# A change to a kernel

A Trainium2 kernel in Tile. Each change is traced through the code before it is run; then its result is given, and at the end why.

## The inputs

From the reference program:

~~~python
D_MODEL = 1024
BATCH = 1
SEQ = 256
DEPTH = 2
CHUNK = 64
Q_BLOCK = 128
N_A_LAYERS = DEPTH // 2
N_B_LAYERS = DEPTH - N_A_LAYERS
RWKV_HEAD = 64
RWKV_HEADS = D_MODEL // RWKV_HEAD
DECAY_LORA = 64
ICLR_LORA = 64
GATE_LORA = 160
LNX_EPS = 64e-5
MLA_HEADS = 16
QK_NOPE = 64
QK_ROPE = 32
V_HEAD = 64
Q_LORA = 384
KV_LORA = 256
ROPE_THETA = 10000.0
NEG_INF = -1e30
D_FF = 2816
CONV_W = 3
NORM_EPS = 1e-6
ROPE_THETA_2 = 500000.0
ROPE_FRACTION = 4
N_MIXERS = 2
DIFF_HEAD_DIM = 64
DIFF_HEADS = D_MODEL // (2 * DIFF_HEAD_DIM)
DIFF_V_DIM = 2 * DIFF_HEAD_DIM
DSA_HEAD_DIM = 64
DSA_HEADS = D_MODEL // DSA_HEAD_DIM
DSA_Q_RANK = D_MODEL // 4
IDX_HEADS = 8
IDX_DIM = 64
TOPK_MAX = 256
D_FF_2 = 4 * D_MODEL
N_DIFF_LAYERS = (DEPTH + 1) // 2
N_DSA_LAYERS = DEPTH // 2
_drawn_inputs = setup_inputs
def setup_inputs(seed=0):
    out = dict(first_inputs(seed))
    for name, value in second_inputs(seed + 1).items():
        if name != "x":
            out[name + "_2"] = value
    return out
def setup_inputs(seed=0):
    import zlib
    import numpy as np
    out = dict(_drawn_inputs(seed))
    spreads = {}
    factors = {'ffn_conv_b': 4.873,
     'a_w1': 6.473,
     'a_w2': 6.807,
     'norm_mix_2': 4.338,
     'norm_mlp_2': 3.507,
     'diff_q_norm_2': 8.0,
     'diff_k_norm_2': 8.0,
     'diff_lam_q1_2': 4.913,
     'diff_lam_k1_2': 8.0,
     'diff_subln_2': 5.899,
     'dsa_cq_norm_2': 7.153,
     'dsa_q_norm_2': 8.0,
     'dsa_k_norm_2': 8.0}
    for name, (base, spread) in spreads.items():
        noise = np.random.default_rng([zlib.crc32(name.encode()), seed]).standard_normal(out[name].shape)
        drawn = base * np.exp(spread * noise) if base else spread * noise
        out[name] = __import__('jax').numpy.asarray(drawn.astype(out[name].dtype))
    for name, factor in factors.items():
        out[name] = (out[name] * factor).astype(out[name].dtype)
    return out
~~~

## The kernel

This version passes the check below. Parts that the changes do not touch are left out, as marked.

~~~python
import math
from contextlib import ExitStack
import numpy as np
import concourse.bass as bass
import concourse.tile as tile
from concourse import mybir
F32 = mybir.dt.float32
F32R = mybir.dt.float32r
I32 = mybir.dt.int32
AF = mybir.ActivationFunctionType
OP = mybir.AluOpType
AX = mybir.AxisListType
T = 256
D = 1024
F1 = 2816
F2 = 4096
EPS = 1e-6
SLOTS = 45
class Feeder:
    def __init__(self, k, plan, raw_ahead=8, split_ahead=6):
        self.k, self.plan = k, plan
        self.raw, self.parts = {}, {}
        self.n_dma = self.n_split = self.n_used = 0
        self.raw_ahead, self.split_ahead = raw_ahead, split_ahead
        self.cap = len(plan)
        self.lo_pool = False
    def prime(self):
        self._dma_to(self.raw_ahead)
    def _dma_to(self, n):
        k = self.k
        while self.n_dma < min(n, len(self.plan)):
            i = self.n_dma
            (nk, w), pieces = self.plan[i]
            t = k.slot([128, nk, w])
            for c0, c1, src in pieces:
                k.nc.sync.dma_start(t[:, :, c0:c1], src)
            self.raw[i] = t
            self.n_dma += 1
    def _split_to(self, n):
        k = self.k
        while self.n_split < min(n, len(self.plan)):
            i = self.n_split
            shape = [128, *self.plan[i][0]]
            self._dma_to(i + 1)
            raw = self.raw.pop(i)
            hi, lo = k.slot(shape, F32R), k.slot(shape, F32R)
            k.nc.scalar.activation(hi, raw, AF.Copy)
            (k.nc.gpsimd if self.lo_pool else k.nc.vector).tensor_tensor(lo, raw, hi, op=OP.subtract)
            self.parts[i] = (hi, lo)
            self.n_split += 1
            self._dma_to(i + 1 + self.raw_ahead)
    def get(self):
# ... lines 53 to 55 left out
        return self.parts.pop(i)
# ... lines 57 to 61 left out
def plan_b(w, rows, cols, width=512, rk=2):
    out = []
    for c0 in range(0, cols, width):
        for kt in range(0, rows // 128, rk):
            out.append(unit(w, kt * 128, min(rk, rows // 128 - kt), c0, width))
# ... lines 67 to 69 left out
class K:
    def __init__(self, ctx, tc):
# ... lines 72 to 78 left out
        self.bg = []
        self.stage = "s"
    def name(self, s):
        self.uid += 1
        return f"{self.stage}_{s}_{self.uid}"
    def slot(self, shape, dt=F32, tag="s4"):
        return self.slots.tile(shape, dt, name=self.name("slot"), tag=tag)
# ... lines 86 to 107 left out
    def sumsq(self, parts, n):
        nc = self.nc
        ss = self.sm(len(parts))
        for i, p in enumerate(parts):
# ... lines 112 to 139 left out
    def feat_tiles(self, nkt=8):
        g = (nkt + 3) // 4
        return ([self.slot([128, 4, T], F32R) for _ in range(g)],
                [self.slot([128, 4, T], F32R) for _ in range(g)])
# ... lines 144 to 148 left out
    def gemm_b(self, *args, **kw):
        for _ in self.gemm_b_steps(*args, **kw):
            pass
    def gemm_b_steps(self, nkt, widths, lhs, done, rk=2, tail=0, head=0, before_b1=None):
        W = self.W
        for h, width in enumerate(widths):
            ps = [self.acc()[:, :width], self.acc()[:, :width]]
            steps = [(k0, min(rk, nkt - k0)) for k0 in range(0, nkt, rk)]
            def mms(b, chunk, kt0, n):
                hi, lo = chunk
                for i in range(n):
                    kt = kt0 + i
                    lh, ll = lhs(kt, b)
                    self.mm3(ps[b], lh, ll, hi[:, i, :], lo[:, i, :], kt == 0, kt == nkt - 1)
                if kt0 + n == nkt:
                    done(h, b, ps[b])
            nh = min(head, len(steps)) if h == 0 else 0
            nt = min(tail, len(steps) - nh) if h == len(widths) - 1 else 0
            if nh:
                ch = []
                for s in steps[:nh]:
                    ch.append(W.get())
                    mms(0, ch[-1], *s)
                    yield
                if before_b1:
                    before_b1()
                for c, s in zip(ch, steps[:nh]):
                    mms(1, c, *s)
                    yield
                W.advance()
            elif h == 0 and before_b1:
                before_b1()
            for s in steps[nh:len(steps) - nt]:
                c = W.get()
                for b in (0, 1):
                    mms(b, c, *s)
                W.advance()
                yield
            if nt:
                ch = []
                for s in steps[len(steps) - nt:]:
                    ch.append(W.get())
                    mms(0, ch[-1], *s)
                    yield
                for c, s in zip(ch, steps[len(steps) - nt:]):
                    mms(1, c, *s)
                    yield
                W.advance()
    def tick(self, n=1):
        while n and self.bg:
            try:
                next(self.bg[0])
                n -= 1
            except StopIteration:
                self.bg.pop(0)
    def drain(self):
        while self.bg:
            self.tick()
    def weave(self, gens, every=1, n=1):
        gens, i = list(gens), 0
        while gens:
            for g in list(gens):
                try:
                    next(g)
                except StopIteration:
                    gens.remove(g)
            i += 1
            if i % every == 0:
                self.tick(n)
    def load_x(self, src):
        self.x = []
        for b in range(2):
            t = self.consts.tile([128, D], F32, name=f"x{b}")
            self.nc.scalar.dma_start(t, src[b * 128:(b + 1) * 128, :])
            self.x.append(t)
# ... lines 224 to 238 left out
    class PostNorm:
        def __init__(self, k, g):
            self.k, self.g = k, g
            self.ss = [k.sm(2, tag="pss", bufs=4) for _ in range(2)]
            self.t = [k.slot([128, D]) for _ in range(2)]
        def half(self, h, b, m):
            k = self.k
            k.sq_part(m, self.ss[b][:, h:h + 1], D)
            c = slice(h * 512, (h + 1) * 512)
            k.nc.vector.tensor_tensor(self.t[b][:, c], m, self.g[:, c], op=OP.mult)
            if h == 1:
                r = k.rstd(self.ss[b])
                for c in (slice(0, 512), slice(512, D)):
                    k.nc.vector.scalar_tensor_tensor(k.x[b][:, c], self.t[b][:, c], r, k.x[b][:, c],
                                                     op0=OP.mult, op1=OP.add)
    class Add:
        def __init__(self, k):
            self.k = k
        def half(self, h, b, m):
            c = slice(h * 512, (h + 1) * 512)
            self.k.nc.vector.tensor_tensor(self.k.x[b][:, c], m, self.k.x[b][:, c], op=OP.add)
    def load_rows_t(self, pieces, name):
        nc = self.nc
        n = sum(r for _, r in pieces)
# ... lines 263 to 272 left out
    def conv_consts(self, l):
        nf = F1 // 128
        rows = [(self.a["ffn_conv_w"][l, j].rearrange("(f p) -> f p", p=128), nf) for j in range(3)]
        rows.append((self.a["ffn_conv_b"][l].rearrange("(f p) -> f p", p=128), nf))
        return self.load_rows_t(rows, f"conv{l}").rearrange("p (j f) -> p j f", j=4)
    def hid_tiles(self, nf):
        n = (nf + 3) // 4
        return ([self.slot([128, 4, T], F32R) for _ in range(n)],
                [self.slot([128, 4, T], F32R) for _ in range(n)])
    def gemm_a(self, hi, lo, out):
        wt = [self.W.get() for _ in range(2)]
        for j in range(2):
            c = slice(j * 128, (j + 1) * 128)
            o = out[:, j * T:(j + 1) * T]
# ... lines 287 to 290 left out
    def conv_ffn_in(self, l, hi, lo, cw):
# ... lines 292 to 294 left out
        for p in range(nf // 2):
# ... lines 296 to 298 left out
            box = self.slot([128, 2, 512])
            gc, hd = box[:, 0], box[:, 1]
            for j in range(2):
                f = 2 * p + j
                o = j * T
                nc.scalar.activation(gc[:, o:o + T], pg[:, o:o + T], AF.Identity, scale=cw[:, 2, f:f + 1],
                                     bias=cw[:, 3, f:f + 1])
                for s in (1, 2):
                    nc.vector.scalar_tensor_tensor(gc[:, o + s:o + T], pg[:, o:o + T - s], cw[:, 2 - s, f:f + 1],
                                                   gc[:, o + s:o + T], op0=OP.mult, op1=OP.add)
# ... lines 309 to 318 left out
    def mlp_in(self, hi, lo):
# ... lines 320 to 322 left out
        for p in range(nf // 2):
            pu = self.acc()
            self.gemm_a(hi, lo, pu)
            box = self.slot([128, 2, 512])
            u, hd = box[:, 0], box[:, 1]
# ... lines 328 to 336 left out
    def hid_lhs(self, H):
        HH, HL = H
# ... lines 339 to 352 left out
    def ffn(self, l, tail=4):
# ... lines 354 to 360 left out
        H = self.conv_ffn_in(l, hi, lo, cw)
        pn = self.PostNorm(self, g3)
        ps = {}
        self.gemm_b(F1 // 128, [512, 512], self.hid_lhs(H), pn.half, tail=tail)
    def mlp(self, i, tail=4):
# ... lines 366 to 370 left out
        H = self.mlp_in(hi, lo)
        self.gemm_b(F2 // 128, [512, 512], self.hid_lhs(H), self.Add(self).half, tail=tail)
    def rope_setup(self):
# ... lines 374 to 381 left out
        box = self.slot([128, 8, 48])
        ang, n, r, inv = (box[:, i].rearrange("p (b f) -> p b f", b=2) for i in range(4))
        pos = box[:, 4, :4].rearrange("p (k b) -> p k b", k=2)
# ... lines 385 to 463 left out
    def attend(self, b, score, V, scale, sel, OH, OL):
# ... lines 465 to 478 left out
        def part2(pr, e):
# ... lines 480 to 484 left out
            if pr[0] % 8 == 5:
                g = pr[0] // 8
                pv = po[g].rearrange("p (k t) -> p k t", k=4)
                h = OH[g][:, :, b * 128:(b + 1) * 128]
                nc.scalar.activation(h, pv, AF.Copy)
                nc.vector.tensor_tensor(OL[g][:, :, b * 128:(b + 1) * 128], pv, h, op=OP.subtract)
        return self.lagged(pairs, part1, part2)
    @staticmethod
    def lagged(items, part1, part2, lag=2):
        st = []
        for it in items:
            st.append((it, part1(it)))
# ... lines 497 to 500 left out
    def feat_lhs(self, H, L):
        return lambda kt, b: (H[kt // 4][:, kt % 4, b * 128:(b + 1) * 128],
                              L[kt // 4][:, kt % 4, b * 128:(b + 1) * 128])
    def plan_mla(self):
        A = self.a
# ... lines 506 to 508 left out
    def mla(self):
# ... lines 510 to 532 left out
        def lat_norm(b, ps, n, g, nk, hi, lo):
# ... lines 534 to 537 left out
            later.append(lambda: self.transpose_split(c, hi, lo, b, range(nk)))
# ... lines 539 to 546 left out
        self.gemm_b(8, [288], self.feat_lhs(KH, KL), kv_done, rk=3)
        self.gemm_b(8, [384], self.feat_lhs(QH, QL), q_done)
        for f in later:
            f()
        V = [self.slot([128, D]) for _ in range(2)]
        KF = [[self.slot([128, 8, 96]) for _ in range(2)] for _ in range(2)]
        QF = [[self.slot([128, 8, 96]) for _ in range(2)] for _ in range(2)]
        KT = [self.slot([128, 4, T]) for _ in range(4)]
        QT = [self.slot([128, 4, T]) for _ in range(4)]
# ... lines 556 to 566 left out
        def up_done(h, b, ps):
# ... lines 568 to 573 left out
            later.append(lambda: to_feature(KF, KT, h, b))
        self.gemm_b(2, [512] * 4, self.feat_lhs(CH, CL), up_done)
        def qu_done(h, b, ps):
# ... lines 577 to 580 left out
            later.append(lambda: to_feature(QF, QT, h, b))
            later.pop(0)()
        self.gemm_b(3, [384] * 4, self.feat_lhs(DH, DL), qu_done)
        for f in later:
            f()
        OH, OL = self.feat_tiles()
# ... lines 587 to 589 left out
        for b in range(2):
            self.attend(b, score, lambda kb, hd: V[kb][:, hd * 64:hd * 64 + 64], 96.0 ** -0.5, None, OH, OL)
        pn = self.PostNorm(self, self.bcast(A["norm_g"][1, 1], D))
        self.gemm_b(8, [512, 512], self.feat_lhs(OH, OL), pn.half, tail=2)
    class QK:
        def __init__(self, k, g):
# ... lines 596 to 611 left out
            self.T = [k.slot([128, 4, T]) for _ in range(2)]
# ... lines 613 to 627 left out
        def flip(self, h, b):
# ... lines 629 to 633 left out
            o = self.T[h][:, :, b * 128:(b + 1) * 128]
# ... lines 635 to 639 left out
        def head(self, hd, lo, hi):
            return self.T[hd // 8][(hd % 2) * 64:(hd % 2) * 64 + 64, hd // 2 % 4, lo:hi]
    def plan_diff(self):
        return plan_b(self.a["diff_w_in_2"][0], D, 3 * D) + plan_b(self.a["diff_w_out_2"][0], D, D)
    def diff(self):
# ... lines 645 to 667 left out
        V = [self.slot([128, D]) for _ in range(2)]
        def done(h, b, ps):
# ... lines 670 to 675 left out
        self.gemm_b(8, [512] * 6, self.feat_lhs(hi, lo), done)
        OH, OL = self.feat_tiles()
        for b in range(2):
# ... lines 679 to 681 left out
            def part1(j):
                es, rs = [], []
                for c in range(2):
                    ps = self.tp()
                    for i in range(2):
                        hd = 2 * (2 * j + i) + c
                        nc.tensor.matmul(ps[:, i * 256:i * 256 + nk], Q.head(hd, b * 128, b * 128 + 128),
                                         Kk.head(hd, 0, nk), start=True, stop=True)
# ... lines 690 to 692 left out
                    es.append(e)
                    rs.append(r)
# ... lines 695 to 700 left out
            def part2(j, a):
# ... lines 702 to 708 left out
                if j % 2 == 1:
# ... lines 710 to 717 left out
                    for i in range(4):
                        c = slice(i * 128, i * 128 + 128)
# ... lines 720 to 723 left out
            for q in range(2):
                self.transpose_split(so[q], OH[q:q + 1], OL[q:q + 1], b, range(4))
        self.gemm_b(8, [512, 512], self.feat_lhs(OH, OL), self.Add(self).half, tail=2)
    def plan_dsa(self):
        w = self.a["dsa_w_in_2"][0]
        out = []
        for kt in range(0, 8, 2):
            r = w[kt * 128:(kt + 2) * 128].rearrange("(k p) n -> p k n", p=128)
            out.append(((2, 328), [(0, 256, r[:, :, :256]), (256, 328, r[:, :, 2304:2376])]))
# ... lines 733 to 735 left out
    def dsa(self):
# ... lines 737 to 746 left out
        V = [self.slot([128, D]) for _ in range(2)]
        IQ = self.slot([128, 4, T])
        IK = self.slot([128, 2, 2, T])[:, 0]
        wi = [self.sm(8, tag="w_idx", bufs=2) for _ in range(2)]
# ... lines 751 to 753 left out
        def first(h, b, ps):
# ... lines 755 to 771 left out
            later.append(flip)
        self.gemm_b(8, [328], self.feat_lhs(hi, lo), first)
# ... lines 774 to 777 left out
        self.gemm_b(8, [512, 512], self.feat_lhs(hi, lo), k_done)
# ... lines 779 to 787 left out
        self.gemm_b(2, [512], self.feat_lhs(CH, CL), iq_done)
# ... lines 789 to 792 left out
        self.gemm_b(2, [512, 512], self.feat_lhs(CH, CL), q_done)
# ... lines 794 to 799 left out
        for b in range(2):
            nk = 128 * (b + 1)
            box = self.slot([128, 4, 256])
            sc, wk, md = box[:, 0, :nk], box[:, 1, :nk], box[:, 2, :nk]
            for j, (i, s) in enumerate(((0, 0), (0, 1), (1, 0), (1, 1))):
                ps = self.tp()
                rows = slice(64 * s, 64 * s + 64)
# ... lines 807 to 821 left out
            for rnd in range(8):
                nc.vector.max(m8, cur)
                nc.vector.match_replace(wk, m8, cur, -3.2e38)
                cur = wk
            nc.vector.tensor_scalar(md, wk, -3.2e38, -1e30, op0=OP.not_equal, op1=OP.mult)
            sel.append(md)
# ... lines 828 to 832 left out
        self.gemm_b(8, [512, 512], self.feat_lhs(hi, lo), v_done)
        OH, OL = self.feat_tiles()
        def score(hd, b, o, nk):
            nc.tensor.matmul(o, Q.head(hd, b * 128, b * 128 + 128), Kk.head(hd, 0, nk), start=True, stop=True)
        for b in range(2):
            self.attend(b, score, lambda kb, hd: V[kb][:, hd * 64:hd * 64 + 64], 0.125, sel[b], OH, OL)
        self.gemm_b(8, [512, 512], self.feat_lhs(OH, OL), self.Add(self).half, tail=2)
# ... lines 840 to 844 left out
    def rwkv_consts(self):
# ... lines 846 to 849 left out
        self.S0 = [self.slot([128, 2, 4, 128])[:, 0] for _ in range(1)]
        box = self.slot([128, 8, 128])
        self.S0.append(box[:, :4, :])
        for t in self.S0:
            nc.gpsimd.memset(t, 0.0)
        t = box[:, 4]
# ... lines 856 to 859 left out
        f = box[:, 5].rearrange("p (b n) -> p b n", b=2)
# ... lines 861 to 864 left out
        m = box[:, 6:8].rearrange("p a (m n) -> p (a m) n", m=2)
# ... lines 866 to 869 left out
        m = cp.tile([128, 32], F32, name="tri32")
        for q in range(4):
            p = slice(32 * q, 32 * q + 32)
            nc.vector.tensor_scalar(m[p], jp[p, p], 0.0, None, op0=OP.is_gt)
        self.tri32 = m
        pi = cp.tile([128, 1], I32, name="part_i")
        nc.gpsimd.iota(pi, pattern=[[1, 1]], base=0, channel_multiplier=1)
        nc.vector.tensor_scalar(pi, pi, 16, None, op0=OP.bitwise_and)
        eo = cp.tile([128, 2], F32, name="even_odd")
        nc.vector.tensor_copy(eo[:, 1:2], pi)
        nc.vector.tensor_scalar(eo[:, 1:2], eo[:, 1:2], 1.0 / 16.0, None, op0=OP.mult)
        nc.vector.tensor_scalar(eo[:, 0:1], eo[:, 1:2], -1.0, 1.0, op0=OP.mult, op1=OP.add)
        self.even, self.odd = eo[:, 0:1], eo[:, 1:2]
    def rwkv(self):
        nc, W, A = self.nc, self.W, self.a
        g0 = self.bcast(A["norm_g"][0, 0], D)
        mu = self.load_rows_t([(A["a_mu"][0].rearrange("i (k p) -> (i k) p", p=128), 48)], "mu")
        mu = mu.rearrange("p (i k) -> p i k", i=6)
        ahead = W.raw_ahead, W.split_ahead
        W.raw_ahead, W.split_ahead = 5, 3
        W.lo_pool = True
        W.prime()
        w1 = self.slot([128, 8, 128])
        nc.sync.dma_start(w1[:, :, :64], A["a_w1"][0].rearrange("(k p) n -> p k n", p=128))
        nc.sync.dma_start(w1[:, :, 64:], A["a_a1"][0].rearrange("(k p) n -> p k n", p=128))
        lora2 = {}
        for n in ("w", "a"):
            t = self.slot([128, D])
            nc.sync.dma_start(t[:64], A[f"a_{n}2"][0])
            nc.sync.dma_start(t[64:65], A[f"a_{n}0"])
            lora2[n] = t
        self.rwkv_consts()
        hf = [self.slot([128, 4, T]) for _ in range(2)]
        for b in range(2):
            h = self.pre_norm(b, g0)
            for g in range(2):
                p = self.tp()
                for i in range(4):
                    kt = 4 * g + i
                    nc.tensor.transpose(p[:, i * 128:(i + 1) * 128], h[:, kt * 128:(kt + 1) * 128], self.ident)
                nc.scalar.activation(hf[g][:, :, b * 128:(b + 1) * 128], p.rearrange("p (k t) -> p k t", k=4),
                                     AF.Copy)
        xx = [self.slot([128, 4, T]) for _ in range(2)]
# ... lines 913 to 920 stand in the diff
                                               op0=OP.mult, op1=OP.add)
            return t
        def split(t):
            hi = [self.slot([128, 4, T], F32R) for _ in range(2)]
            lo = [self.slot([128, 4, T], F32R) for _ in range(2)]
            for g in range(2):
                nc.scalar.activation(hi[g], t[g], AF.Copy)
                nc.vector.tensor_tensor(lo[g], t[g], hi[g], op=OP.subtract)
            return hi, lo
        raw = {}
        def project(n, parts):
# ... lines 932 to 938 stand in the diff
                p = self.tp()
                for kt in range(8):
                    nc.tensor.matmul(p[:64, :T], w1[:, kt, 64 * i:64 * i + 64], x[kt // 4][:, kt % 4], start=kt == 0,
                                     stop=kt == 7)
                    if kt % 4 == 3:
                        yield
                nc.scalar.activation(hid[:64, i], p[:64, :T], AF.Copy if i else AF.Tanh)
            nc.vector.memset(hid[64:65, 0:2], 1.0)
        def gate_in(hid):
            g1 = [self.slot([128, 4, 160]) for _ in range(2)]
            for j in range(2):
                nc.sync.dma_start(g1[j], A["a_g1"][0, 512 * j:512 * (j + 1)].rearrange("(k p) n -> p k n", p=128))
            xg = shifted(5)
            yield
            pg = self.tp()
            for c0, c1 in ((0, 128), (128, 160)):
                o = pg[:c1 - c0, :T] if c0 == 0 else pg[:c1 - c0, T:]
                for kt in range(8):
                    nc.tensor.matmul(o, g1[kt // 4][:, kt % 4, c0:c1], xg[kt // 4][:, kt % 4], start=kt == 0,
                                     stop=kt == 7)
                    if kt % 4 == 3:
                        yield
            nc.scalar.activation(hid[:, 2], pg[:, :T], AF.Sigmoid)
# ... lines 962 to 979 stand in the diff
        nc.sync.dma_start(g2a, A["a_g2"][0, :128])
        nc.sync.dma_start(g2b[:32], A["a_g2"][0, 128:])
        self.rope_setup()
        OH, OL = self.feat_tiles()
# ... lines 984 to 1000 stand in the diff
        for i, n in enumerate(names):
            v = self.a[n].rearrange("a h n -> a (h n)") if n == "a_r_k" else self.a[n]
            v = v[0, 512 * H:512 * (H + 1)]
            self.nc.sync.dma_start(t[:, i], bass.AP(tensor=v.tensor, offset=v.offset, ap=[[0, 128], [1, 512]]))
        return [t[:, i:i + 1, :].to_broadcast([128, 2, 512]) for i in range(len(names))]
    def rwkv_decay(self, H, E, hid, lora2):
        nc = self.nc
        cols = slice(512 * H, 512 * (H + 1))
        sl = lambda: self.slot([128, 2, 512])
        SG, AA = sl(), sl()
        for i, (n, t) in enumerate((("w", SG), ("a", AA))):
            for b in range(2):
                p = self.acc()
                nc.tensor.matmul(p, hid[:65, i, b * 128:(b + 1) * 128], lora2[n][:65, cols], start=True, stop=True)
                nc.scalar.activation(t[:, b], p, AF.Sigmoid)
                yield
        EP, EN, EA = sl(), sl(), sl()
        for b in range(2):
            p = self.acc()
            nc.tensor.matmul(p, self.cum_m, SG[:, b], start=True, stop=True)
            nc.vector.scalar_tensor_tensor(EA[:, b], SG[:, b], self.dec_c, p, op0=OP.mult, op1=OP.add)
            nc.scalar.activation(EP[:, b], p, AF.Exp)
            nc.scalar.activation(EN[:, b], p, AF.Exp, scale=-1.0)
            yield
        nc.scalar.activation(EA, EA, AF.Exp)
        pf = self.tp()
        for ft in range(4):
            for b in range(2):
                nc.tensor.matmul(pf[:, ft * 64:(ft + 1) * 64], SG[:, b, ft * 128:(ft + 1) * 128], self.f_cols[:, b],
                                 start=b == 0, stop=b == 1)
        f = self.sm(4, tag="f4", bufs=2)
        nc.scalar.activation(f, pf[:, :256].rearrange("p (f n) -> p f n", f=4)[:, :, 0], AF.Exp)
        E.update(SG=SG, AA=AA, EP=EP, EN=EN, EA=EA, f=f)
    def rwkv_keys(self, H, E, raw):
        nc = self.nc
        k_k, k_a = self.rwkv_vecs(H, "a_k_k", "a_k_a")
        heads = lambda t: t.rearrange("p b (h n) -> p (b h) n", h=8)
        K_, AA, EN, EA, SQ = raw["k"][H], E["AA"], E["EN"], E["EA"], E["SG"]
        KK, t1 = self.slot([128, 2, 512]), self.slot([128, 2, 512])
        nc.vector.tensor_tensor(KK, K_, k_k, op=OP.mult)
        nc.scalar.activation(SQ, KK, AF.Square)
        nc.vector.scalar_tensor_tensor(t1, AA, -1.0, k_a, op0=OP.add, op1=OP.mult)
        nc.vector.tensor_tensor(AA, AA, EN, op=OP.mult)
        yield
        ss, rn = self.sm(16), self.sm(16)
        nc.vector.tensor_reduce(ss, heads(SQ), axis=AX.X, op=OP.add)
        nc.gpsimd.tensor_scalar(rn, ss, 1e-24, None, op0=OP.max)
        nc.gpsimd.tensor_tensor(rn, rn, self.mhalf, op=OP.pow)
        yield
        nc.vector.scalar_tensor_tensor(K_, t1, 1.0, K_, op0=OP.add, op1=OP.mult)
        nc.vector.tensor_tensor(EN, K_, EN, op=OP.mult)
        yield
        nc.vector.tensor_tensor(heads(KK), heads(KK), self.over_cols(rn, 64), op=OP.mult)
        nc.vector.scalar_tensor_tensor(EA, KK, -1.0, EA, op0=OP.mult, op1=OP.mult)
        nc.vector.tensor_tensor(AA, KK, AA, op=OP.mult)
        yield
        F = []
        for t in (EA, AA, EN):
            F.append(self.feat_major(t))
            yield
        E.update(F=F, B=AA, Kt=EN)
    def feat_major(self, src):
        nc = self.nc
        t = self.slot([128, 4, T])
        for b in range(2):
            p = self.tp()
            for ft in range(4):
                nc.tensor.transpose(p[:, ft * 128:(ft + 1) * 128], src[:, b, ft * 128:(ft + 1) * 128], self.ident)
            nc.scalar.activation(t[:, :, b * 128:(b + 1) * 128], p.rearrange("p (f t) -> p f t", f=4), AF.Copy)
        return t
    @staticmethod
    def hb(b, hd):
        return (hd % 2) * 8 + b * 4 + hd // 2
    def rwkv_base_init(self):
        nc = self.nc
        self.Y32 = self.slot([128, 2, 512])
# ... lines 1077 to 1094 stand in the diff
            rows = slice(sub * 64, sub * 64 + 64)
            for b in range(2):
                for ft in range(4):
                    o = (b * 4 + ft) * 32
                    for i in range(4):
                        s = slice(32 * i, 32 * i + 32)
                        c = slice(128 * b + 32 * i, 128 * b + 32 * i + 32)
                        nc.tensor.matmul(p[s, o:o + 32], F[1][rows, ft, c], F[0][rows, ft, c], start=True, stop=True)
            nc.vector.tensor_tensor(M32[:, sub * 8:sub * 8 + 8], p[:, :256].rearrange("p (h c) -> p h c", h=8),
                                    self.over_heads(self.tri32, 8), op=OP.mult)
            yield
        Dv = Dt[:, :, :16].rearrange("p j h -> p h j")
# ... lines 1107 to 1115 stand in the diff
            lv = L[:, r, :, :r].rearrange("p k (o m) -> p k o m", o=1).to_broadcast([128, 2, r, r])
            xv = X16[:, :r, :, :r].rearrange("p c k m -> p k c m")
            nc.vector.tensor_tensor(pv, lv, xv, op=OP.mult)
            nc.vector.tensor_reduce(X16[:, :r, :, r].rearrange("p c k -> p k c"), pv, axis=AX.X, op=OP.add)
# ... lines 1120 to 1141 stand in the diff
        nc.vector.scalar_tensor_tensor(Y32[:, :, 16:], yh, self.odd, pz[:, :256].rearrange("p (h c) -> p h c", h=16),
                                       op0=OP.mult, op1=OP.add)
        E["Y32"] = Y32
    def rwkv_scores(self, E, b, rhs, kind):
        nc = self.nc
        F = E["F"]
        tok = slice(128 * b, 128 * b + 128)
        S = {}
        st = [self.slot([128, 2, 4, 128]) for _ in range(2)]
        for t in st:
            nc.gpsimd.memset(t[64:, :, :, :64], 0.0)
        tri = self.tri64[:, 2 * kind:2 * kind + 1]
        for q, (sub, f0) in enumerate(((0, 0), (1, 0), (0, 2), (1, 2))):
            s = st[q // 2][:, q % 2]
            rows = slice(sub * 64, sub * 64 + 64)
            p = self.tp()
            for j in range(2):
                ft = f0 + j
                for m in range(2):
                    o = (2 * j + m) * 128
                    nc.tensor.matmul(p[:, o:o + 128], F[m + 1][rows, ft, tok], rhs(ft, rows),
                                     start=True, stop=True)
                    S[2 * ft + sub, m] = s[:, 2 * j + m]
            pv = p.rearrange("p (m t) -> p m t", m=4)
            nc.scalar.activation(s[:64, :, 64:], pv[:64, :, 64:], AF.Copy)
            nc.vector.tensor_tensor(s[:64, :, :64], pv[:64, :, :64], tri[:64].to_broadcast([64, 4, 64]), op=OP.mult)
            nc.vector.tensor_tensor(s[64:, :, 64:], pv[64:, :, 64:], tri[64:].to_broadcast([64, 4, 64]), op=OP.mult)
            yield
        return S
    def rwkv_solve(self, H, b, E, V):
        nc = self.nc
        F = E["F"]
        tok = slice(128 * b, 128 * b + 128)
        M = yield from self.rwkv_scores(E, b, lambda ft, rows: F[0][rows, ft, tok], 0)
        pr, pu = self.acc(), self.tp()
        for hd in range(8):
            c = slice(hd * 64, hd * 64 + 64)
            nc.tensor.matmul(pr[:, c], M[hd, 1], V[:, b, c], start=hd == 0, stop=False, skip_group_check=True)
        if b:
            for ft in range(4):
                c = slice(ft * 128, ft * 128 + 128)
                nc.tensor.matmul(pr[:, c], F[0][:, ft, tok], E["S0"][:, ft], start=False, stop=False,
                                 skip_group_check=True)
        RU = self.slot([128, 2, 512])
        Rs, U = RU[:, 0], RU[:, 1]
        for i in range(4):
            s = slice(32 * i, 32 * i + 32)
            if i:
                for hd in range(8):
                    c = slice(hd * 64, hd * 64 + 64)
# ... lines 1192 to 1194 left out
            yield
            for hd in range(8):
                c = slice(hd * 64, hd * 64 + 64)
                nc.tensor.matmul(pu[s, c], E["Y32"][s, self.hb(b, hd), :], Rs[s, c], start=True, stop=True)
            nc.vector.tensor_copy(U[s], pu[s])
            yield
        E["U", b] = U
        if b == 0:
            pS = self.tp()
            for ft in range(4):
                c = slice(ft * 128, ft * 128 + 128)
                nc.tensor.matmul(pS[:, c], E["Kt"][:, 0, c], V[:, 0, c], start=True, stop=False)
                nc.tensor.matmul(pS[:, c], E["B"][:, 0, c], U[:, c], start=False, stop=True)
            pv = pS.rearrange("p (f v) -> p f v", f=4)
            S0 = E["S0"] = self.S0[H]
            for sub in range(2):
                r = slice(sub * 64, sub * 64 + 64)
                nc.vector.tensor_tensor(S0[r, :, r], pv[r, :, r],
                                        E["f"][r].rearrange("p (f o) -> p f o", o=1).to_broadcast([64, 4, 64]),
                                        op=OP.mult)
    def rwkv_query(self, H, E, raw, hid, g2):
        nc = self.nc
        cols = slice(512 * H, 512 * (H + 1))
        r_k, lnx_w = self.rwkv_vecs(H, "a_r_k", "a_lnx_w")
        lnx_b, = self.rwkv_vecs(H, "a_lnx_b")
        heads = lambda t: t.rearrange("p b (h n) -> p (b h) n", h=8)
        R, V, EP = raw["r"][H], raw["v"][H], E["EP"]
        nc.vector.tensor_tensor(EP, R, EP, op=OP.mult)
        yield
        E["RT"] = self.feat_major(EP)
        yield
        rk = self.slot([128, 2, 512])
        nc.gpsimd.tensor_tensor(rk, E["Kt"], r_k, op=OP.mult)
        nc.vector.tensor_tensor(rk, EP, rk, op=OP.mult)
        bon = self.sm(16)
        nc.vector.tensor_reduce(bon, heads(rk), axis=AX.X, op=OP.add)
        T2, G = self.slot([128, 2, 512]), self.slot([128, 2, 512])
        for b in range(2):
            p = self.acc()
            nc.tensor.matmul(p, hid[:, 2, b * 128:(b + 1) * 128], g2[0][:, cols], start=True, stop=False)
            nc.tensor.matmul(p, hid[:32, 3, b * 128:(b + 1) * 128], g2[1][:32, cols], start=False, stop=True)
            nc.scalar.activation(G[:, b], p, AF.Copy)
            yield
        nc.gpsimd.tensor_tensor(heads(T2), heads(V), self.over_cols(bon, 64), op=OP.mult)
        nc.gpsimd.tensor_tensor(T2, T2, lnx_b, op=OP.add)
        nc.gpsimd.tensor_tensor(T2, T2, G, op=OP.mult)
        nc.gpsimd.tensor_tensor(G, G, lnx_w, op=OP.mult)
        E.update(T2=T2, G=G)
    def rwkv_out(self, H, b, E, V, OH, OL):
        nc = self.nc
        U, RT = E["U", b], E["RT"]
        Aq = yield from self.rwkv_scores(E, b, lambda ft, rows: RT[rows, ft, b * 128:(b + 1) * 128], 1)
        py = self.acc()
# ... lines 1248 to 1253 stand in the diff
                c = slice(ft * 128, ft * 128 + 128)
                nc.tensor.matmul(py[:, c], RT[:, ft, b * 128:(b + 1) * 128], E["S0"][:, ft], start=False, stop=True,
                                 skip_group_check=True)
        yield
        hv = lambda t: t.rearrange("p (h n) -> p h n", h=8)
        sl = self.slot([128, 2, 512])
        yc, sq = sl[:, 0], sl[:, 1]
        m, v, r = self.sm(8), self.sm(8), self.sm(8)
        nc.vector.tensor_reduce(m, hv(py), axis=AX.X, op=OP.add)
        nc.vector.tensor_scalar(m, m, 1.0 / 64.0, None, op0=OP.mult)
        nc.vector.tensor_tensor(hv(yc), hv(py), self.over_cols(m, 64), op=OP.subtract)
        nc.scalar.activation(sq, yc, AF.Square, scale=0.125)
        yield
        nc.vector.tensor_reduce(v, hv(sq), axis=AX.X, op=OP.add)
        nc.gpsimd.tensor_scalar(v, v, 64e-5, None, op0=OP.add)
        nc.gpsimd.tensor_tensor(r, v, self.mhalf[:, :8], op=OP.pow)
        nc.vector.tensor_tensor(yc, yc, E["G"][:, b], op=OP.mult)
        nc.vector.tensor_tensor(hv(yc), hv(yc), self.over_cols(r, 64), op=OP.mult)
        nc.vector.tensor_tensor(yc, yc, E["T2"][:, b], op=OP.add)
        self.transpose_split(yc, [OH], [OL], b, range(4))
STAGES = ["rwkv", "ffn0", "mla", "ffn1", "diff", "mlp0", "dsa", "mlp1"]
def tile_kernel(tc, names, aps, stages=tuple(STAGES)):
    with ExitStack() as ctx:
        k = K(ctx, tc)
        k.a = dict(zip(names, aps))
        out = aps[len(names)]
        x = k.a["x"].rearrange("b t d -> (b t) d")
        o = out.rearrange("b t d -> (b t) d")
        plans = {"rwkv": lambda: k.plan_rwkv(), "mla": lambda: k.plan_mla(), "diff": lambda: k.plan_diff(),
                 "dsa": lambda: k.plan_dsa(), "ffn0": lambda: k.plan_ffn(0), "ffn1": lambda: k.plan_ffn(1),
                 "mlp0": lambda: k.plan_mlp(0), "mlp1": lambda: k.plan_mlp(1)}
        runs = {"rwkv": lambda: k.rwkv(), "mla": lambda: k.mla(), "diff": lambda: k.diff(),
                "dsa": lambda: k.dsa(), "ffn0": lambda: k.ffn(0), "ffn1": lambda: k.ffn(1),
                "mlp0": lambda: k.mlp(0), "mlp1": lambda: k.mlp(1)}
        plan = []
        for s in stages:
            plan += plans[s]()
        k.load_x(x)
        k.W = Feeder(k, plan)
        k.setup()
        for s in stages:
            k.stage = s
# ... lines 1296 to 1306 left out
def kernel(**inputs):
    import numpy as _np
    import concourse.bacc as _bacc
    import concourse.tile as _tile
    from concourse import mybir as _mybir
    from concourse.bass_utils import run_bass_kernel_spmd as _run
    nc = _bacc.Bacc("TRN2", target_bir_lowering=False, num_devices=1)
    arrays, args = {}, []
    for name in _INS:
        a = _np.ascontiguousarray(inputs[name])
        arrays[f"in_{name}_dram"] = a
        args.append(nc.dram_tensor(f"in_{name}_dram", a.shape, _mybir.dt.from_np(a.dtype), kind="ExternalInput").ap())
    for i, (shape, dtype) in enumerate(_OUTS):
        dt = _mybir.dt.from_np(_np.dtype(dtype))
        args.append(nc.dram_tensor(f"out_{i}_dram", shape, dt, kind="ExternalOutput").ap())
# ... lines 1322 to 1326 left out
~~~

## The check

Each version is built for the chip and then run in the instruction-level simulator with its race detector on. The run must end, and the outputs must be finite and agree with the reference within bounds. A version can fail by a data race, a semaphore race, a deadlock, NaN or inf, wrong values, a read of memory that it has not written, or a refusal by the build. The simulator fills memory that was never written with NaN and refuses most reads of bytes that still belong to an earlier tile. Tile gives a tile its slot at its first write; tiles of one tag take their slots in the order in which the code first writes them, while other ready work may be reordered; a deadlock over slots is found when the kernel is built.

## Change 1, to the kernel above

~~~diff
--- before.py
+++ after.py
@@ -913,8 +913,8 @@
         for g in range(2):
             nc.vector.tensor_tensor(xx[g][:, :, 1:], hf[g][:, :, :T - 1], hf[g][:, :, 1:], op=OP.subtract)
             nc.vector.tensor_scalar(xx[g][:, :, 0:1], hf[g][:, :, 0:1], -1.0, None, op0=OP.mult)
-        def shifted(i):
-            t = [self.slot([128, 4, T]) for _ in range(2)]
+        def shifted(i, t=None):
+            t = t or [self.slot([128, 4, T]) for _ in range(2)]
             for kt in range(8):
                 g, q = divmod(kt, 4)
                 nc.vector.scalar_tensor_tensor(t[g][:, q], xx[g][:, q], mu[:, i, kt:kt + 1], hf[g][:, q],
@@ -932,7 +932,7 @@
             raw[n] = [self.slot([128, 2, 512]) for _ in range(2)]
             def done(h, b, ps):
                 nc.scalar.activation(raw[n][h][:, b], ps, AF.Copy)
-            self.bg.append(self.gemm_b_steps(8, [512, 512], self.feat_lhs(*parts), done))
+            return self.gemm_b_steps(8, [512, 512], self.feat_lhs(*parts), done)
         def lora_in(hid):
             for i, n in ((0, 3), (1, 4)):
                 x = shifted(n)
@@ -962,18 +962,20 @@
             nc.scalar.activation(hid[:32, 3], pg[:32, T:], AF.Sigmoid)
         hid = self.slot([128, 4, T])
         E = [{}, {}]
-        project("k", split(shifted(1)))
+        self.bg.append(project("k", split(shifted(1))))
         self.weave([lora_in(hid)])
+        self.bg.append(gate_in(hid))
         self.weave([self.rwkv_decay(H, E[H], hid, lora2) for H in range(2)])
         xv = split(shifted(2))
         self.drain()
-        project("v", xv)
+        self.bg.append(project("v", xv))
         self.weave([self.rwkv_keys(H, E[H], raw) for H in range(2)])
-        self.bg.append(gate_in(hid))
+        def last():
+            shifted(0, xx)
+            yield from project("r", split(xx))
+        self.bg.append(last())
         self.rwkv_base_init()
         self.weave([self.rwkv_base(H, E[H]) for H in range(2)])
-        self.drain()
-        project("r", split(shifted(0)))
         self.weave([self.rwkv_solve(H, 0, E[H], raw["v"][H]) for H in range(2)])
         self.drain()
         g2a, g2b = self.slot([128, D]), self.slot([128, D])
@@ -984,17 +986,12 @@
         def first_out(H):
             yield from self.rwkv_query(H, E[H], raw, hid, (g2a, g2b))
             yield from self.rwkv_out(H, 0, E[H], raw["v"][H], OH[H], OL[H])
-        self.w_o_ticks = 0
         self.weave([self.rwkv_solve(H, 1, E[H], raw["v"][H]) for H in range(2)] + [first_out(H) for H in range(2)])
         W.raw_ahead, W.split_ahead = ahead
         W.lo_pool = False
         pn = self.PostNorm(self, self.bcast(A["norm_g"][0, 1], D))
-        self.bg.append(self.gemm_b_steps(8, [512, 512], self.feat_lhs(OH, OL), pn.half, head=4, tail=2))
-        for H in range(2):
-            for _ in self.rwkv_out(H, 1, E[H], raw["v"][H], OH[H], OL[H]):
-                if len(self.bg) and self.w_o_ticks < 4:
-                    self.tick()
-                    self.w_o_ticks += 1
+        self.bg.append(self.gemm_b_steps(8, [512, 512], self.feat_lhs(OH, OL), pn.half, head=4, tail=2, before_b1=lambda: None))
+        self.weave([self.rwkv_out(H, 1, E[H], raw["v"][H], OH[H], OL[H]) for H in range(2)])
         self.drain()
     def rwkv_vecs(self, H, *names):
         t = self.slot([128, 2, 512])
@@ -1077,18 +1074,18 @@
         self.base_t = []
         for H in range(2):
             box = [self.slot([128, 2, 16, 32]) for _ in range(2)]
-            Dt, Moff, P1z = box[0][:, 0], box[0][:, 1], box[1][:, 0]
-            X16 = box[1][:, 1].rearrange("p c (k r) -> p c k r", k=2)
-            for t in (Dt, Moff, P1z, X16):
+            Dt, Moff = box[0][:, 0], box[0][:, 1]
+            X16 = box[1][:, 0].rearrange("p c (k r) -> p c k r", k=2)
+            for t in (Dt, Moff, X16):
                 nc.gpsimd.memset(t, 0.0)
             for r in range(16):
                 nc.gpsimd.memset(X16[:, r, :, r:r + 1], 1.0)
-            self.base_t.append((Dt, Moff, P1z, X16))
+            self.base_t.append((Dt, Moff, X16, box[1][:, 1].rearrange("p a b -> p (a b)")))
     def rwkv_base(self, H, E):
         nc = self.nc
         F = E["F"]
-        Dt, Moff, P1z, X16 = self.base_t[H]
-        wk, Xc = self.slot([128, 2, 512]), self.slot([128, 2, 512])
+        Dt, Moff, X16, Lf = self.base_t[H]
+        Xc = self.slot([128, 2, 512])
         M32, Y32 = (t.rearrange("p (h c) -> p h c", h=16) for t in (Xc[:, 0], self.Y32[:, H]))
         for sub in range(2):
             p = self.tp()
@@ -1107,9 +1104,9 @@
         nc.vector.tensor_scalar(Dv, M32[:, :, :16], self.even, None, op0=OP.mult)
         nc.vector.scalar_tensor_tensor(Dv, M32[:, :, 16:], self.odd, Dv, op0=OP.mult, op1=OP.add)
         nc.vector.tensor_scalar(Moff[:, :, 16:], M32[:, :, 16:], self.even, None, op0=OP.mult)
-        L = wk[:, 0].rearrange("p (t k s) -> p t k s", t=16, k=2)
-        nc.vector.transpose(wk[:, 0], Dt.rearrange("p a b -> p (a b)"))
-        prod = wk[:, 1, :2 * 15 * 15].rearrange("p (k n) -> p k n", k=2)
+        L = Lf.rearrange("p (t k s) -> p t k s", t=16, k=2)
+        nc.vector.transpose(Lf, Dt.rearrange("p a b -> p (a b)"))
+        prod = Xc[:, 1, :2 * 15 * 15].rearrange("p (k n) -> p k n", k=2)
         nc.vector.tensor_copy(X16[:, 0, :, 1], L[:, 1, :, 0])
         for r in range(2, 16):
             pv = prod[:, :, :r * r].rearrange("p k (c m) -> p k c m", c=r)
@@ -1120,22 +1117,22 @@
             if r % 2:
                 yield
         Xv, Yc = (Xc[:, i].rearrange("p (c h) -> p c h", c=16) for i in range(2))
-        nc.vector.tensor_copy(wk[:, 0].rearrange("p (r k c) -> p r k c", r=16, k=2), X16.rearrange("p c k r -> p r k c"))
+        nc.vector.tensor_copy(Lf.rearrange("p (r k c) -> p r k c", r=16, k=2), X16.rearrange("p c k r -> p r k c"))
         nc.vector.transpose(Xc[:, 0], X16.rearrange("p a b c -> p (a b c)"))
-        nc.vector.transpose(Xc[:, 1], wk[:, 0])
+        nc.vector.transpose(Xc[:, 1], Lf)
         yield
         p1 = self.tp()
         for h in range(16):
             for i in range(4):
                 s = slice(32 * i, 32 * i + 32)
                 nc.tensor.matmul(p1[s, h * 16:(h + 1) * 16], Moff[s, h, :], Xv[s, :, h], start=True, stop=True)
-        nc.vector.tensor_copy(P1z[:, :, :16], p1[:, :256].rearrange("p (h c) -> p h c", h=16))
+        nc.vector.tensor_copy(Dt[:, :, :16], p1[:, :256].rearrange("p (h c) -> p h c", h=16))
         yield
         pz = self.tp()
         for h in range(16):
             for i in range(4):
                 s = slice(32 * i, 32 * i + 32)
-                nc.tensor.matmul(pz[s, h * 16:(h + 1) * 16], P1z[s, h, :], Yc[s, :, h], start=True, stop=True)
+                nc.tensor.matmul(pz[s, h * 16:(h + 1) * 16], Dt[s, h, :], Yc[s, :, h], start=True, stop=True)
         yield
         yh = Yc[:, :, :16].rearrange("p c h -> p h c")
         nc.vector.tensor_scalar(Y32[:, :, :16], yh, self.even, None, op0=OP.mult)
@@ -1248,6 +1245,8 @@
         for hd in range(8):
             c = slice(hd * 64, hd * 64 + 64)
             nc.tensor.matmul(py[:, c], Aq[hd, 1], V[:, b, c], start=hd == 0, stop=False, skip_group_check=True)
+        for hd in range(8):
+            c = slice(hd * 64, hd * 64 + 64)
             nc.tensor.matmul(py[:, c], Aq[hd, 0], U[:, c], start=False, stop=not b, skip_group_check=True)
         if b:
             for ft in range(4):
~~~

### Trace

1. The hunks, in the diff's order.
- `shifted(i, t=None)`: an optional destination pair replaces two fresh `s4` slots.
- `project`: returns its generator instead of appending it to `bg`.
- `rwkv` body: `gate_in` moves to the decay phase. `last()` computes `shifted(0, xx)` in place and then projects r. The drain before solve 0 goes.
- Tail of `rwkv`: the `w_o_ticks` cap goes. `gemm_b_steps(..., head=4, tail=2, before_b1=lambda: None)` is in `bg` under a `weave` of both `rwkv_out(H, 1)`.
- `rwkv_base_init` and `rwkv_base`: `P1z` and `wk` go. `Lf` is `box[1][:, 1]`, `prod` is in `Xc[:, 1]`, and P1 goes into `Dt[:, :, :16]`.
- `rwkv_out`: the `Aq[hd, 1]` and `Aq[hd, 0]` matmuls into `py` become two loops.

2. In-place shift. Is `xx` or `hf` needed after `shifted(0, xx)`? Each of the 8 instructions reads `xx[g][:, q]` and `hf[g][:, q]` and writes the same `xx[g][:, q]`, element on element. Earlier readers are `shifted(1)`, `(3)`, `(4)`, `(5)` and `(2)`. All are emitted before `self.drain()` ends, and `last()` is appended after that. `split(xx)` reads the new values, and nobody reads the old ones afterwards.

3. The removed drain. Is `raw["v"]` complete before `rwkv_solve(H, 0, ...)` reads it? Project v has two widths of 4 steps, so 8 yields, the last of them after both `mms` and `done`. `rwkv_keys` yields 4 times plus 3 in the feature loop, so 7, and its finishing round makes 8 rounds and 8 ticks. Tick 8 performs the final step, so v is written before the base phase. In base, the printed yields are 2 (sub), 7 (odd r from 3 to 15) and then 3, giving 12 and so 13 rounds. One tick first absorbs v's end and goes on to `last()`, which has 8 yields, so r completes there too. The drain after solve 0 covers `raw["r"]` anyway. Feeder order remains k, v, r, o, and `gate_in` does not call `W.get`.

4. Gate moved earlier. It writes `hid[:, 2]` and `hid[:32, 3]`, while decay reads `hid[:65, 0]` and `hid[:65, 1]`: separate columns. The drain before keys finishes the gate, and its reader `rwkv_query` comes much later. Closed.

5. Slots, out of 45. At `xv` the live set is hf 2, xx 2, hid 1, consts 2, raw k 2, E 10, g1 2, xg 2, shifted 2 and split 4, which is 29. The feeder adds about 5 raw tiles and 3 or 4 split pairs, so 11 to 13. That gives 40 to 42. In base: F 6, EP/AA/EN 6, v 2, hf and xx 4, hid 1, consts 2, Y32 1, base_t 4, Xc 2 and split r 4 is 32. hf is released before the split, so 30, and raw r takes the place of xx. No excess over 45 shows here.

6. Base buffers. Are the upper halves of `Dt` still zero when it serves as the P1 operand? Its memset covers it all, `Dv` writes only `Dt[:, :, :16]`, and the new copy writes the same `[:, :, :16]`, so columns 16 to 31 keep zero as in `P1z`. The old contents were consumed by `nc.vector.transpose(Lf, Dt...)`. `Lf` is written whole by that transpose before `L` is read, and is rewritten whole by the copy after the r loop. `prod` uses 450 of the 512 columns of `Xc[:, 1]`. Each `pv` is written before its reduce, and the second transpose overwrites `Xc[:, 1]` only after the loop. `M32` is in `Xc[:, 0]`, a different half. These reuses hold.

7. Matmul order in `py`. `start=hd == 0` stands only on the first matmul. By the PSUM page of the Trainium skill that clears the bits over the bank and quadrants. The other `Aq[hd, 1]` writes then overwrite where bits are clear, and each later `Aq[hd, 0]` adds to the same columns. The sum is the same.

8. Tail of `rwkv`. Does the background GEMM reach its b=1 half before `OH`, `OL` hold block 1? `bg` was drained after solve 0 and nothing is appended until this GEMM, so it is `bg[0]`. `nkt=8, rk=2` gives 4 steps, and `head=4` gives `nh = 4`.
- Ticks 1 to 4: `mms(0, ...)` on kt 0-1, 2-3, 4-5 and 6-7, reading columns 0:128, written by `first_out`.
- Tick 5: `before_b1()` returns None and emits nothing; then `mms(1, c, 0, 2)`, whose `feat_lhs` is `H[0][:, 0..1, 128:256]` and the same of L.
- Ticks 6 and 7: kt 2-3 and 4-5 of block 1.

9. The writer of those columns. `rwkv_out(H, 1)` yields 4 times inside `rwkv_scores` (q = 0 to 3), once after `py`, and once after `sq`. Only its seventh `next` reaches `self.transpose_split(yc, [OH], [OL], b, range(4))`. `weave` has `every=1, n=1`, so one tick follows each round. Round 1 is tick 1, round 4 is tick 4, and round 5 (both generators stopped after `py`) is tick 5. The writers of `OH[0][:, :, 128:256]` are emitted in round 7, two rounds after the first read.

10. Could something order that read behind the write? Tile derives a dependency from the accesses already traced. At tick 5 the only traced writes to `OH[0]` are the b=0 columns, so the matmul gets no wait on a write that comes later; the later write instead waits for the read. The old loop had `self.w_o_ticks < 4`, which stopped at exactly the four b=0 steps. That limit is gone, and the lambda supplies no output steps. `OH` and `OL` come fresh from `feat_tiles()`, and nothing fills them beforehand.

11. Accumulators at the tail: two `ps` and two `py` make four. Solve 0 with project r in the old code had the same four, and the pool line is left out. This is of less weight than step 9.

12. Weighing. Steps 2 to 7 close. Step 9 holds on every schedule, since it is fixed by emission order: the output projection's b=1 matmuls take columns 128:256 of slots whose bytes there were not written for this tile. The forecast is a refused read of unwritten or earlier-tile bytes, met before any wrong number could be compared.

Verdict before the run: it reads memory that it has not written, or goes out of bounds (chance of passing: 4 in 100).

### Result

The version read memory that it had not written, or went out of bounds.

~~~text
RuntimeError: Attempt to read data for sbuf tensor rwkv_slot_253_1804 (id: 202) accessed memory that's potentially conflicting with
  - rwkv_slot_152_680 (line 85, 
~~~

## Trying a fix

Step 9 found it. rwkv_slot_253_1804 is likely an OH or OL tile from feat_tiles, and rwkv_slot_152_680 the earlier tile on its bytes; the message is cut after "line 85,". The empty before_b1 must finish both rwkv_out(H, 1) generators before tick 5 emits its matmuls.

~~~diff
--- before.py
+++ after.py
@@ -991,6 +991,11 @@
         W.lo_pool = False
         pn = self.PostNorm(self, self.bcast(A["norm_g"][0, 1], D))
-        self.bg.append(self.gemm_b_steps(8, [512, 512], self.feat_lhs(OH, OL), pn.half, head=4, tail=2, before_b1=lambda: None))
-        self.weave([self.rwkv_out(H, 1, E[H], raw["v"][H], OH[H], OL[H]) for H in range(2)])
+        outs = [self.rwkv_out(H, 1, E[H], raw["v"][H], OH[H], OL[H]) for H in range(2)]
+        def finish():
+            for g in outs:
+                for _ in g:
+                    pass
+        self.bg.append(self.gemm_b_steps(8, [512, 512], self.feat_lhs(OH, OL), pn.half, head=4, tail=2, before_b1=finish))
+        self.weave(outs)
         self.drain()
     def rwkv_vecs(self, H, *names):
~~~

Ticks 1 to 4 still emit the b=0 steps under the weave. Tick 5 first exhausts both output generators, so all block 1 writers precede the b=1 matmuls. Neither generator is running then, and finish calls no tick, so nothing re-enters bg[0]; weave then meets StopIteration and drops both. The risks are slots or accumulators: four score tiles beside four held weight chunks, and two py beside ps, with pool sizes partly unseen. A second fault elsewhere in the change seems less likely. Chance of passing: 84 in 100.

The patched version passed the check.

The run confirms that nothing else in the change fails this check; the patched version was not run on a chip. The patch cures the fault, giving up the two-generator interleave after `py`. "must finish both" is too wide: ticks 5 and 6 read only `OH[0]` and `OL[0]`, so they need only the H=0 writers. That the named tile is `OH` or `OL` stays a guess. `SLOTS = 45` is printed and the accumulator pool's size is not, but the passing build shows that neither runs short. No hunk was tested alone.

## Why change 1 failed

The rule comes from the code's emission order: a read emitted before the write it needs gets no wait on that write. The passing kernel held this off with `self.w_o_ticks < 4`, which stopped the background steps at the end of block 0. On a chip (not run) the matmuls would multiply old bytes, so the output would be wrong.

The trace in hindsight. Steps 8 and 9 decided it, with step 10 naming the lost limit. The recount agrees: fifth tick against seventh round.

Step 12 is too wide in "the output projection's b=1 matmuls take columns 128:256 of slots whose bytes there were not written". Only ticks 5 and 6, kt 0 to 3, do so. Tick 7 follows the round 7 writers, so kt 4 to 7 read written data.

Steps 5 and 11 rested on estimates or a left-out pool line. The patched version keeps the other hunks and passes, so neither is a fault that the check finds there, and the doubts of steps 2 to 7 are likewise settled for the simulator.

To carry over. When a generator whose steps read a buffer part by part is advanced by background ticks, count the ticks against the rounds in which each part is written, especially when a tick limit is removed.
